# A change to a kernel

A Trainium2 kernel in raw Bass. Each change is traced through the code before it is run; then its result is given, and at the end why.

## The inputs

From the reference program:

~~~python
D_MODEL = 1024
BATCH = 1
SEQ = 512
DEPTH = 1
N_META = 16
DN_HEADS = 8
DN_HEAD_DIM = 128
DN_WIDTH = DN_HEADS * DN_HEAD_DIM
DN_CONV = 4
CHUNK = 64
SC_WIDTH = D_MODEL
SC_CONV = 3
D_FF = -(-8 * D_MODEL // (3 * 256)) * 256
EPS = 1e-6
PROJ_WIDTHS = (DN_WIDTH, DN_WIDTH, DN_WIDTH, DN_WIDTH, DN_HEADS, DN_HEADS,
               SC_WIDTH, SC_WIDTH, SC_WIDTH, D_MODEL, D_MODEL)
IN_WIDTH = sum(PROJ_WIDTHS)
kernel_name = "hybrid_gdn_shortconv_meta_block"
_drawn_inputs = setup_inputs
def setup_inputs(seed: int = 0) -> dict:
    key = jax.random.key(seed)
    ks = jax.random.split(key, 20)
    f32 = jnp.float32
    def nrm(k, shape, scale):
        return jax.random.normal(k, shape, f32) * scale
    def gain(k, shape):
        return 1.0 + 0.02 * jax.random.normal(k, shape, f32)
    dt = jnp.exp(jax.random.uniform(ks[5], (DEPTH, DN_HEADS), f32, np.log(1e-3), np.log(1e-1)))
    return {
        "x": nrm(ks[0], (BATCH, SEQ, D_MODEL), 1.0),
        "meta_tokens": nrm(ks[1], (N_META, D_MODEL), 1.0),
        "norm1": gain(ks[2], (DEPTH, D_MODEL)),
        "w_in": nrm(ks[3], (DEPTH, D_MODEL, IN_WIDTH), D_MODEL ** -0.5),
        "conv_qkv": nrm(ks[4], (DEPTH, DN_CONV, 3 * DN_WIDTH), DN_CONV ** -0.5),
        "a_log": jnp.log(jax.random.uniform(ks[6], (DEPTH, DN_HEADS), f32, 1.0, 16.0)),
        "dt_bias": dt + jnp.log(-jnp.expm1(-dt)),
        "o_norm": gain(ks[7], (DEPTH, DN_HEAD_DIM)),
        "w_dn_out": nrm(ks[8], (DEPTH, DN_WIDTH, D_MODEL), DN_WIDTH ** -0.5),
        "conv_sc": nrm(ks[9], (DEPTH, SC_CONV, SC_WIDTH), SC_CONV ** -0.5),
        "w_sc_out": nrm(ks[10], (DEPTH, SC_WIDTH, D_MODEL), SC_WIDTH ** -0.5),
        "w_o": nrm(ks[11], (DEPTH, D_MODEL, D_MODEL), D_MODEL ** -0.5),
        "norm2": gain(ks[12], (DEPTH, D_MODEL)),
        "w_gate_up": nrm(ks[13], (DEPTH, D_MODEL, 2 * D_FF), D_MODEL ** -0.5),
        "w_down": nrm(ks[14], (DEPTH, D_FF, D_MODEL), D_FF ** -0.5),
        "final_norm": gain(ks[15], (D_MODEL,)),
    }
def setup_inputs(seed=0):
    import zlib
    import numpy as np
    out = dict(_drawn_inputs(seed))
    spreads = {}
    factors = {'norm1': 2.668, 'o_norm': 28.74, 'norm2': 13.072, 'final_norm': 8.188}
    for name, (base, spread) in spreads.items():
        noise = np.random.default_rng([zlib.crc32(name.encode()), seed]).standard_normal(out[name].shape)
        drawn = base * np.exp(spread * noise) if base else spread * noise
        out[name] = __import__('jax').numpy.asarray(drawn.astype(out[name].dtype))
    for name, factor in factors.items():
        out[name] = (out[name] * factor).astype(out[name].dtype)
    return out
~~~

## The kernel

This version passes the check below. Parts that the changes do not touch are left out, as marked.

~~~python
from contextlib import ExitStack
import concourse.bass as bass
from concourse import mybir
D = 1024
T = 512
META = 16
L = META + T
HALF = L // 2
HEADS = 8
FF = 2816
KT = D // 128
FT = FF // 128
NJ = T // 128
EPS = 1e-6
LEVELS = [2, 4, 8, 16, 32, 64]
META_LEVELS = 3
WARM = 28
MASKED = LEVELS.index(32)
BLOCKS = [(kind, h) for h in range(HEADS) for kind in ("q", "k", "v", "z", "c", "u", "b")]
# ... lines 20 to 23 left out
MAIN = len(BLOCKS)
DOWN = FT * KT // 8
STREAM = MAIN + DOWN
AT = {b: n for n, b in enumerate(BLOCKS)}
# ... lines 28 to 33 stand in the diff
ROWS_AT = [7 * h + 2 for h in range(1, HEADS)]
NORM1, NORM2, NORMF = 0, 8, 16
CQKV = 24
CSC = CQKV + 24 * 4
# ... lines 38 to 41 left out
CI, CTRI, CREV, CLEV = 0, 1, 2, 3
# ... lines 43 to 53 left out
def hybrid_block_kernel(nc, h_t, w_stream, w_ba, small, consts, out):
# ... lines 55 to 59 left out
    with ctx:
        def sem(name):
            return ctx.enter_context(nc.semaphore(name))
        def sb(name, shape, dt=f32, where=ctx):
            return where.enter_context(nc.sbuf_tensor(name, shape, dt))
        bank = [ctx.enter_context(nc.psum_tensor(f"bank{i}", [128, 512], f32)) for i in range(8)]
        big = [bank[0:2], bank[2:4]]
        dbank = bank[4:8]
        cst = sb("cst", [128, NCONST, 128])
        ident, tri, rev = (cst[:, c, :] for c in (CI, CTRI, CREV))
# ... lines 70 to 77 left out
        og_hi = sb("og_hi", [128, KT, T], f32r)
        og_lo = sb("og_lo", [128, KT, T], f32r)
        mix_mem = ExitStack()
# ... lines 81 to 91 left out
        qkv = sb("qkv", [128, 3, L], f32, mix_mem)
        zs = sb("zs", [128, 2, T], f32, mix_mem)
        tile4 = [128, NJ, 128]
        xt = sb("xt", [128, 2, NJ, 128], f32, mix_mem)
        xd = sb("xd", tile4, f32, mix_mem)
        am = sb("am", tile4, f32, mix_mem)
        alev = sb("alev", [128, MASKED, NJ, 128], f32, mix_mem)
        tm = sb("tm", tile4, f32, mix_mem)
# ... lines 100 to 112 stand in the diff
        state = sb("state", [128, 128], f32, mix_mem)
        g = sb("g", [128, NJ + 1, HEADS], f32, mix_mem)
        ga1 = sb("ga1", [128, NJ + 1, HEADS], f32, mix_mem)
        ga2 = sb("ga2", [128, NJ + 1, HEADS], f32, mix_mem)
        beta = sb("beta", [128, NJ + 1, HEADS], f32, mix_mem)
        gc = sb("gc", [128, NJ + 1, HEADS], f32, mix_mem)
        erev = sb("erev", [128, NJ + 1, HEADS], f32, mix_mem)
        etot = sb("etot", [128, NJ, HEADS], f32, mix_mem)
        be = sb("be", [128, NJ, HEADS], f32, mix_mem)
        nea = sb("nea", [128, HEADS], f32, mix_mem)
        on_scaled = sb("on_scaled", [128, 1], f32, mix_mem)
# ... lines 124 to 132 left out
        mkdec = sb("mkdec", [META, 128], f32, mix_mem)
        mvb = sb("mvb", [META, 128], f32, mix_mem)
        mvnew = wba[0:META, :]
# ... lines 136 to 141 left out
        qsq = h_in[:, 2:4, 0:T]
# ... lines 143 to 145 left out
        split_mem = ExitStack()
        before = 2 * KT * L + 2 * KT * T + KT * L + 2 * (3 + L) + 2 * L + L + 2 * T + 3 * L + 2 * T
        sb("before_split", [128, before + 2 * T], f32, split_mem)
        sb("xd_split", tile4, f32, split_mem)
        k_lo = sb("k_lo", tile4, f32r, split_mem)
        sb("between_split", [128, MASKED, NJ, 128], f32, split_mem)
        k_hi = sb("k_hi", tile4, f32r, split_mem)
        sb("um_split", tile4, f32, split_mem)
        qo_hi = sb("qo_hi", tile4, f32r, split_mem)
        sb("kdec_split", tile4, f32, split_mem)
        sb("vb_split", tile4, f32, split_mem)
        sb("qdec_split", tile4, f32, split_mem)
        o_lo = sb("o_lo", tile4, f32r, split_mem)
        split_mem.close()
        ffn_mem = ctx.enter_context(ExitStack())
        f_hi = sb("f_hi", [128, FT, T], f32r, ffn_mem)
        f_lo = sb("f_lo", [128, FT, T], f32r, ffn_mem)
# ... lines 163 to 171 left out
        const_in, small_in, ba_in, h_again, stored = (sem(n) for n in ("const_in", "small_in", "ba_in", "h_again", "stored"))
        h_loaded = [sem(f"h_loaded{part}") for part in range(4)]
        w_in = [sem(f"w_in{slot}") for slot in range(3)]
        act_chain, dve_chain, pool_chain = sem("act_chain"), sem("dve_chain"), sem("pool_chain")
        ones_ready, ones_split, cleared, zeroed = (
            sem(n) for n in ("ones_ready", "ones_split", "cleared", "zeroed"))
# ... lines 178 to 184 left out
        ln_ready, g_ready, cums_done, exps_ready, tokens_ready = (
            sem(n) for n in ("ln_ready", "g_ready", "cums_done", "exps_ready", "tokens_ready"))
        raw_ready, conv_ready, qkv_ready, zs_ready, c_ready, c_used, ge_ready = (
            sem(n) for n in ("raw_ready", "conv_ready", "qkv_ready", "zs_ready", "c_ready", "c_used", "ge_ready"))
        yb_ready, ybhi_ready, yblo_ready, yblo_last, mixb_ready, dn_gated = (
            sem(n) for n in ("yb_ready", "ybhi_ready", "yblo_ready", "yblo_last", "mixb_ready", "dn_gated"))
        q_squared, k_squared, km_squared, k_split, k_sums = (
            sem(n) for n in ("q_squared", "k_squared", "km_squared", "k_split", "k_sums"))
        km_sums, km_copied, k_root, k_ready = (
            sem(n) for n in ("km_sums", "km_copied", "k_root", "k_ready"))
        gc_turned, rows_ready, rows_out, row_in, dif_ready, mx_ready, xd_ready, egc_ready = (
            sem(n) for n in ("gc_turned", "rows_ready", "rows_out", "row_in", "dif_ready", "mx_ready", "xd_ready", "egc_ready"))
        xb_ready, xt_ready, tm_set, v_turned, vb_ready = (
            sem(n) for n in ("xb_ready", "xt_ready", "tm_set", "v_turned", "vb_ready"))
        kk_done, mpre_done, k_turned, kd_ready, a_ready, ma_ready, mkv_ready = (
            sem(n) for n in ("kk_done", "mpre_done", "k_turned", "kd_ready", "a_ready", "ma_ready", "mkv_ready"))
        alev_ready, t_ready, u_ready, mt_ready, mt_turned, mu_ready, qk_done = (
            sem(n) for n in ("alev_ready", "t_ready", "u_ready", "mt_ready", "mt_turned", "mu_ready", "qk_done"))
        qkt_ready, qdec_ready, u_tap0 = (
# ... lines 204 to 211 stand in the diff
            sem(n) for n in ("h1_ready", "hnhi_ready", "hnlo_ready", "sqt_ready", "sqa_ready", "h_sums", "rs2_ready"))
        tg_ready, sg_ready, sg2_ready, f_ready, fhi_ready, flo_ready, h2_ready = (
            sem(n) for n in ("tg_ready", "sg_ready", "sg2_ready", "f_ready", "fhi_ready", "flo_ready", "h2_ready"))
        h2_squared, sqf_ready, last_sums, y_ready = (
            sem(n) for n in ("h2_squared", "sqf_ready", "last_sums", "y_ready"))
# ... lines 217 to 224 left out
        def flat(t):
            return t[:, :, :].rearrange("p j c -> p (j c)")
        def per_chunk(t, h, first=0, n=NJ):
# ... lines 228 to 263 left out
        def _(pool):
            chain = [0]
            def link(ins):
                chain[0] += 1
                ins.then_inc(pool_chain, 1)
                pool.wait_ge(pool_chain, chain[0])
            def mult(to, a, b):
                return nc.gpsimd.tensor_tensor(to, a, b, ALU.mult)
# ... lines 272 to 277 left out
            def split_weights(n, half):
# ... lines 279 to 282 left out
                nc.gpsimd.tensor_tensor(w_lo[:, n % 2, at], w_raw[:, n % 3, at], w_hi[:, n % 2, at].bitcast(f32),
                                        ALU.subtract).then_inc(wlo_ready, 1)
            split_weights(0, 0)
            split_weights(0, 1)
            for k in range(1, KT, 2):
                pool.wait_ge(xhi_ready, k + 1)
                nc.gpsimd.tensor_tensor(x_lo[:, k, :], xnf[k % 4], x_hi[:, k, :].bitcast(f32),
                                        ALU.subtract).then_inc(xlo_ready, 1)
            def level_mask(l):
                b = LEVELS[l]
# ... lines 293 to 300 stand in the diff
                        if step == 1:
                            pool.wait_ge(ma_ready, h + 1)
                            link(mult(mt[:, :], ma[:, :], cst[0:META, CLEV, 0:META]))
                            nc.gpsimd.tensor_tensor(mt[:, :], ident[0:META, 0:META], mt[:, :], ALU.subtract)
                            for l in range(META_LEVELS):
# ... lines 306 to 310 left out
                        if step == 3:
                            pool.wait_ge(conv_ready, 4 * h + 4)
                            level_mask(2)
                            pool.wait_ge(qkv_ready, 3 * h + 1)
                            pool.wait_ge(egc_ready, h + 1)
# ... lines 316 to 325 stand in the diff
                    pool.wait_ge(ybhi_ready, (0 if kind == "b" else KT) + m + 1)
                    nc.gpsimd.tensor_tensor(yb_lo[:, m, :], ybf, yb_hi[:, m, :].bitcast(f32), ALU.subtract).then_inc(yblo_ready, 1)
                if kind == "wo":
# ... lines 329 to 331 left out
                    else:
                        pool.wait_ge(sqa_ready, m)
                        nc.gpsimd.tensor_tensor(sqa[:, :], sqa[:, :], sqt[:, m % 2, :], ALU.add).then_inc(sqa_ready, 1)
                if kind == "up":
                    pool.wait_ge(fhi_ready, m + 1)
                    nc.gpsimd.tensor_tensor(f_lo[:, m, :], ff[:, :], f_hi[:, m, :].bitcast(f32), ALU.subtract).then_inc(flo_ready, 1)
# ... lines 338 to 356 left out
        def _(act):
            chain = [0]
            def link(ins):
                chain[0] += 1
                ins.then_inc(act_chain, 1)
                act.wait_ge(act_chain, chain[0])
            def copy(to, x):
                return nc.scalar.activation(to, x, ACT.Copy)
            def inverse_root(to, sums, scale, eps_column):
                link(nc.scalar.activation(to, sums, ACT.Ln, scale=scale, bias=eps[:, eps_column:eps_column + 1]))
                return nc.scalar.activation(to, to, ACT.Exp, scale=-0.5)
# ... lines 368 to 420 left out
            def decay_rows():
                act.wait_ge(gc_turned, 1)
                copy(gc_rows[:, META:L], dbank[3][0:HEADS, :])
                copy(gc_rows[:, 0:META], dbank[1][0:HEADS, 384:384 + META]).then_inc(rows_ready, 1)
# ... lines 425 to 435 left out
            def decay_factors(h):
                act.wait_ge(dif_ready, h + 1)
                nc.scalar.activation(mx[:, :], mx[:, :], ACT.Exp, scale=-1.0).then_inc(mx_ready, 1)
                xth = flat(xt[:, h % 2, :, :])
# ... lines 440 to 459 stand in the diff
                            nc.scalar.activation(dbank[2][:, 0:256].rearrange("p (a c) -> p a c", c=128),
                                                 ones.unsqueeze(1).broadcast_to([128, 2, 128]), ACT.Copy,
                                                 scale=0.0).then_inc(cleared, 1)
                        if step == 4:
                            act.wait_ge(mt_turned, h + 1)
                            copy(mu[:, :], dbank[0][0:META, 0:META]).then_inc(mu_ready, 1)
                        if 3 <= step <= 13 and step % 2:
                            l = (step - 3) // 2
                            b = LEVELS[l]
                            act.wait_ge(p_done, len(LEVELS) * h + l + 1)
# ... lines 470 to 474 left out
                            else:
                                for rows, second, at in level_blocks(b):
                                    ins = copy(pbx[rows, :, second], compact(dbank[1])[rows, :, at])
                            ins.then_inc(pb_ready, 1)
# ... lines 479 to 500 stand in the diff
                            if step == 20:
                                act.wait_ge(qkv_ready, 3 * nxt + 2)
                                nc.scalar.activation(sqm[:, :], qkv[:, 1, 0:META], ACT.Square).then_inc(km_squared, 1)
                            if step == 21:
                                act.wait_ge(qkv_ready, 3 * nxt + 2)
                                link(nc.scalar.activation(flat(am), qkv[:, 1, META:L], ACT.Square))
                                copy(flat(k_hi), flat(am)).then_inc(k_squared, 1)
                            if step == 24:
                                act.wait_ge(k_sums, nxt + 1)
                                act.wait_ge(km_copied, nxt + 1)
                                inverse_root(sqm[:, :], sqm[:, :], 1.0, 0)
                                inverse_root(flat(am), dbank[2][:, :], 1.0, 0).then_inc(k_root, 1)
# ... lines 513 to 524 stand in the diff
                act.wait_ge(block_done, n + 1)
                if kind in ("q", "k", "v"):
                    c = conv_number(kind, m)
# ... lines 528 to 535 left out
                    if kind == "q" and m:
                        act.wait_ge(qkv_ready, 3 * m)
                    if kind == "v":
                        act.wait_ge(qkv_ready, 3 * m + 1)
                    last = CQKV + 4 * (8 * ("q", "k", "v").index(kind) + m) + 3
                    for s in range(2):
                        nc.scalar.activation(cv[:, c % 2, s * HALF:(s + 1) * HALF], p[s][:, 0:HALF], ACT.Copy,
                                             scale=sm[:, last:last + 1])
# ... lines 544 to 569 left out
                if kind == "wo":
                    act.wait_ge(h1_ready, m + 1)
                    nc.scalar.activation(og_hi[:, m, :], h1[:, m, :], ACT.Copy,
                                         scale=sm[:, NORM2 + m:NORM2 + m + 1]).then_inc(hnhi_ready, 1)
# ... lines 574 to 594 left out
            for n in range(STREAM + 1):
# ... lines 596 to 613 left out
                if n == 1:
                    token_factors()
                if n == 2:
# ... lines 617 to 623 stand in the diff
                    m = DOWN_ENDS[n]
                    act.wait_ge(h2_ready, m + 1)
                    if m >= 2:
# ... lines 627 to 629 left out
            inverse_root(rs2[:, :], dbank[0][:, :], 1.0 / D, 0).then_inc(rs2_ready, 1)
        @block.vector
        def _(dve):
            chain = [0]
            def link(ins):
                chain[0] += 1
                ins.then_inc(dve_chain, 1)
                dve.wait_ge(dve_chain, chain[0])
            def mult(to, a, b):
                return nc.vector.tensor_tensor(to, a, b, ALU.mult)
# ... lines 640 to 647 left out
            for k in range(KT + 2):
# ... lines 649 to 653 left out
                if k >= 2 and k % 2 == 0:
                    dve.wait_ge(xhi_ready, k - 1)
                    nc.vector.tensor_tensor(x_lo[:, k - 2, :], xnf[(k - 2) % 4], x_hi[:, k - 2, :].bitcast(f32),
                                            ALU.subtract).then_inc(xlo_even, 1)
            dve.wait_ge(wba_hi_ready, 1)
            nc.vector.tensor_tensor(wba_lo[:, :, :].rearrange("p k c -> p (k c)"), wba[:, :],
                                    wba_hi[:, :, :].rearrange("p k c -> p (k c)").bitcast(f32), ALU.subtract).then_inc(wba_ready, 1)
            def token_factors():
# ... lines 662 to 665 left out
                nc.vector.tensor_tensor(ga1[:, :, :], ba[:, :, HEADS:16], dtb, ALU.add).then_inc(az_ready, 1)
# ... lines 667 to 669 left out
                link(nc.vector.tensor_scalar(nea[:, :], nea[:, :], -1.0, None, ALU.mult))
                dve.wait_ge(ln_ready, 1)
                link(nc.vector.tensor_scalar(ga1[:, :, :], ga1[:, :, :], 0.0, None, ALU.max))
                link(nc.vector.tensor_tensor(ga1[:, :, :], ga1[:, :, :], ga2[:, :, :], ALU.add))
# ... lines 674 to 689 stand in the diff
                            mult(flat(am), dbank[1][:, :], flat(am)).then_inc(a_ready, 1)
                            dve.wait_ge(a_ready, h + 1)
                            dve.wait_ge(tm_set, h + 1)
                            t = cols4(tm[:, :, :], 1, 0)
                            link(mult(t, cols4(am[:, :, :], 1, 0), const_cols(cst[:, CLEV, :], 1, 0)))
                            nc.vector.tensor_tensor(t, const_cols(ident, 1, 0), t, ALU.subtract).then_inc(t_ready, 1)
# ... lines 696 to 699 left out
                            nc.vector.tensor_scalar(mkdec[:, :], mbank[0:META, 0:128], erev[0:META, 0, h:h + 1], None, ALU.mult)
                            nc.vector.tensor_scalar(mvb[:, :], mbank[0:META, 128:256], beta[0:META, 0, h:h + 1], None,
                                                    ALU.mult).then_inc(mkv_ready, 1)
# ... lines 703 to 719 stand in the diff
                                nc.vector.tensor_tensor(u, u, mbank[0:META, 256:264].rearrange("p (g b) -> p g b", b=mb), ALU.subtract)
                            if 1 <= l < META_LEVELS:
                                t = cols(mt[:, :], mb, 0)
                                nc.vector.tensor_tensor(t, t, dbank[3][0:META, 256:264].rearrange("p (g b) -> p g b", b=mb), ALU.subtract)
                            if l >= MASKED:
                                for first, second, at in level_blocks(b):
                                    u = um[first, :, second]
                                    ins = nc.vector.tensor_tensor(u, u, compact(mbank)[first, :, at], ALU.subtract)
                                ins.then_inc(u_updated, 1)
                                if l < len(LEVELS) - 1:
                                    for first, second, at in level_blocks(b)[:1]:
                                        t = tm[second, :, first]
                                        ins = nc.vector.tensor_tensor(t, t, compact(dbank[3])[second, :, at], ALU.subtract)
                                    ins.then_inc(t_updated, 1)
                            else:
                                u = cols(flat(um), b, 1)
                                nc.vector.tensor_tensor(u, u, mbank[:, 0:256].rearrange("p (g b) -> p g b", b=b),
# ... lines 737 to 755 stand in the diff
                                dve.wait_ge(k_squared, nxt + 1)
                                low_part(k_lo, am, k_hi).then_inc(k_split, 1)
                            if step == 25:
# ... lines 759 to 767 stand in the diff
                                mult(xtn, xtn, all_chunks(tri)).then_inc(xt_ready, 1)
# ... lines 769 to 780 stand in the diff
                n = taps.shape[1] - 1
                for j in range(n):
                    xj = x[:, first_column + j:first_column + j + L]
                    ins = nc.vector.scalar_tensor_tensor(to, xj, taps[:, j:j + 1], to, ALU.mult, ALU.add)
# ... lines 785 to 788 left out
            def evacuate(n, kind, m):
# ... lines 790 to 796 left out
                if kind == "u":
# ... lines 798 to 811 left out
                    to, x = cv[:, c % 2, :], raw[:, c % 2, :]
# ... lines 813 to 887 left out
        def _(pe):
            def mm(o, w, x, start=True, stop=True):
                return nc.tensor.matmul(o, w, x, start=start, stop=stop)
# ... lines 891 to 921 left out
            def token_sums():
# ... lines 923 to 928 left out
                mm(dbank[1][0:META, 104:112], rev[0:META, 0:META], g[0:META, 0, :]).then_inc(cums_done, 1)
            def turn_decays():
# ... lines 931 to 933 left out
                nc.tensor.transpose(dbank[1][0:HEADS, 384:384 + META], gc[0:META, 0, :], ident[0:META, 0:META]).then_inc(gc_turned, 1)
            def spread_sums(o, high, low):
                mm(o[:, :], ones_r[:, :], high, stop=False)
                return mm(o[:, :], ones_r[:, :], low, start=False)
            def delta_steps():
                turn = nc.tensor.transpose
                c128 = [slice(128 * j, 128 * (j + 1)) for j in range(NJ)]
                c64 = [slice(64 * j, 64 * (j + 1)) for j in range(NJ)]
# ... lines 942 to 972 stand in the diff
                            done = len(LEVELS) * h + l
                            if l == 0:
                                pe.wait_ge(u_ready, h + 1)
                            else:
                                pe.wait_ge(u_updated, done)
# ... lines 978 to 981 left out
                            if l == 1:
                                pe.wait_ge(mu_ready, h + 1)
                            if 1 <= l <= META_LEVELS:
                                mm(dbank[1][0:META, 256:264], malev[:, l - 1, :], cols(mu[:, :], LEVELS[l - 1], 1))
                            for j in range(NJ):
                                if l < MASKED:
                                    for rows, at in tiles32:
                                        ins = mm(compact(dbank[1])[rows, j, at], alev[rows, l, j, rows],
                                                 cols(um[rows, j, rows], b, 1))
                                else:
# ... lines 992 to 997 stand in the diff
                            done = len(LEVELS) * h + l
# ... lines 999 to 1017 stand in the diff
                                pe.wait_ge(cleared, h + 1)
                            for j in range(NJ):
                                if l < MASKED:
# ... lines 1021 to 1023 left out
                                else:
                                    for first, second, at in level_blocks(b):
                                        ins = mm(compact(dbank[2])[first, j, at], tm[first, j, first], pbx[first, j, second])
                                    if l < len(LEVELS) - 1:
                                        for first, second, at in level_blocks(b)[:1]:
# ... lines 1029 to 1052 stand in the diff
                            ins = mm(dbank[3][:, c128[j]], vnew[:, :], xt[:, h % 2, j, :], start=False)
                            if j == NJ - 1:
                                ins.then_inc(o_done, 1)
                        if nxt < HEADS:
                            if step == 21:
                                if h >= 0:
                                    pe.wait_ge(vn_ready, NJ * (h + 1) - 1)
                                else:
                                    pe.wait_ge(tokens_ready, 1)
                                pe.wait_ge(km_squared, nxt + 1)
                                mm(dbank[1][:, 256:256 + META], ones, sqm[:, :]).then_inc(km_sums, 1)
                            if step == 23:
                                pe.wait_ge(km_copied, nxt + 1)
                                pe.wait_ge(k_split, nxt + 1)
# ... lines 1067 to 1077 stand in the diff
                                ins = turn(dbank[0][:, c128[j]], vh[:, tok[j]], ident)
                            ins.then_inc(v_turned, 1)
                        yield
            delta = delta_steps()
            for n, (kind, m) in enumerate(BLOCKS):
# ... lines 1083 to 1086 left out
                if kind == "dn":
                    pe.wait_ge(oglo_ready, KT)
# ... lines 1089 to 1189 left out
~~~

## The check

Each version is built for the chip and then run in the instruction-level simulator with its race detector on. The run must end, and the outputs must be finite and agree with the reference within bounds. A version can fail by a data race, a semaphore race, a deadlock, NaN or inf, wrong values, a read of memory that it has not written, or a refusal by the build. The simulator fills memory that was never written with NaN and refuses most reads of bytes that still belong to an earlier tile.

## Change 1, to the kernel above

~~~diff
--- before.py
+++ after.py
@@ -28,6 +28,7 @@
 WIDE = ("q", "k", "v", "c", "u")
 CONV = ("q", "k", "v", "u")
 STEPS = 28
+TRAIL = 8
 PRE = 20
 DELTA_FROM = 4
 DECAY = 18
@@ -100,13 +101,12 @@
         um = sb("um", tile4, f32, mix_mem)
         pb = h_in[:, KT - 4:KT, :].rearrange("p k l -> p (k l)")[:, 0:MASKED * T].rearrange(
             "p (l j c) -> p l j c", l=MASKED, c=128)
-        kbe = sb("kbe", tile4, f32, mix_mem)
+        sb("qo_room", tile4, f32, mix_mem)
         kdec = sb("kdec", tile4, f32, mix_mem)
         vb = sb("vb", tile4, f32, mix_mem)
         qdec = sb("qdec", tile4, f32, mix_mem)
-        nwt = sb("nwt", tile4, f32, mix_mem)
-        osq = nwt
-        pbx = nwt
+        osq = sb("osq", tile4, f32, mix_mem)
+        pbx = osq
         sqm = sb("sqm", [128, META], f32, mix_mem)
         ngc = sb("ngc", [128, NJ + 1, HEADS], f32, mix_mem)
         vnew = sb("vnew", [128, 128], f32, mix_mem)
@@ -204,8 +204,8 @@
             sem(n) for n in ("qkt_ready", "qdec_ready", "u_tap0"))
         p_done, pb_ready, du_done, u_updated, t_updated, mv_done, mv_ready = (
             sem(n) for n in ("p_done", "pb_ready", "du_done", "u_updated", "t_updated", "mv_done", "mv_ready"))
-        w_done, nwt_ready, vn_done, vn_ready, ds_done, state_ready, o_done = (
-            sem(n) for n in ("w_done", "nwt_ready", "vn_done", "vn_ready", "ds_done", "state_ready", "o_done"))
+        ms_done, ks_done, r_ready, vn_done, vn_ready, ds_done, state_ready, o_done = (
+            sem(n) for n in ("ms_done", "ks_done", "r_ready", "vn_done", "vn_ready", "ds_done", "state_ready", "o_done"))
         o_squared, o_added, o_high, o_split, o_sums, o_root, ogf_ready, oghi_ready, oglo_ready = (
             sem(n) for n in ("o_squared", "o_added", "o_high", "o_split", "o_sums", "o_root", "ogf_ready", "oghi_ready", "oglo_ready"))
         h1_ready, hnhi_ready, hnlo_ready, sqt_ready, sqa_ready, h_sums, rs2_ready = (
@@ -293,8 +293,15 @@
                 mult(cols4(alev[:, l, :, :], b, 0), cols4(am[:, :, :], b, 0),
                      const_cols(cst[:, CLEV + 1 + l, :], b, 0)).then_inc(alev_ready, 1)
             def delta_steps():
-                for h in range(-1, HEADS):
-                    for step in range(0 if h >= 0 else PRE, STEPS):
+                for h in range(-1, HEADS + 1):
+                    for step in range(0 if h >= 0 else PRE, STEPS if h < HEADS else TRAIL):
+                        if step == 7 and h >= 1:
+                            pool.wait_ge(oghi_ready, h)
+                            nc.gpsimd.tensor_tensor(og_lo[:, h - 1, :], flat(xd), og_hi[:, h - 1, :].bitcast(f32),
+                                                    ALU.subtract).then_inc(oglo_ready, 1)
+                        if h == HEADS:
+                            yield
+                            continue
                         if step == 0:
                             pool.wait_ge(a_ready, h + 1)
                             level_mask(0)
@@ -316,10 +323,6 @@
                             mult(flat(qdec), flat(eg), qkv[:, 0, META:L]).then_inc(qdec_ready, 1)
                         if step == 4:
                             level_mask(3)
-                        if step == 27 and h >= 0:
-                            pool.wait_ge(oghi_ready, h + 1)
-                            nc.gpsimd.tensor_tensor(og_lo[:, h, :], flat(xd), og_hi[:, h, :].bitcast(f32),
-                                                    ALU.subtract).then_inc(oglo_ready, 1)
                         yield
             def evacuate(n, kind, m):
                 if kind == "b" or kind == "dn" and m < KT - 1:
@@ -440,20 +443,28 @@
                 nc.scalar.activation(xth, xth, ACT.Exp, scale=-1.0).then_inc(xd_ready, 1)
                 nc.scalar.activation(flat(eg), gc_row[:, META:L], ACT.Exp).then_inc(egc_ready, 1)
             def delta_steps():
-                for h in range(-1, HEADS):
+                for h in range(-1, HEADS + 1):
                     nxt = h + 1
-                    for step in range(0 if h >= 0 else PRE, STEPS):
+                    for step in range(0 if h >= 0 else PRE, STEPS if h < HEADS else TRAIL):
+                        if step == 0 and h >= 1:
+                            act.wait_ge(o_sums, h)
+                            inverse_root(flat(osq), dbank[0][:, :], 1.0, 1).then_inc(o_root, 1)
+                        if step == 6 and h >= 1:
+                            act.wait_ge(ogf_ready, h)
+                            copy(og_hi[:, h - 1, :], flat(xd)).then_inc(oghi_ready, 1)
+                        if h == HEADS:
+                            yield
+                            continue
                         if h < 0 and step == 22:
                             act.wait_ge(rows_out, 16)
                             act.dma_start(gc_row, gc_dram[0:1, :].broadcast_to([128, L])).then_inc(row_in, 16)
                         if nxt < HEADS and step == (DECAY if h >= 0 else 24):
                             decay_gaps(nxt)
-                        if step == 1:
+                        if step == 8:
                             act.wait_ge(k_turned, h + 1)
-                            for to, factor, first in ((kbe, be, 0), (kdec, erev, 1)):
-                                for j in range(NJ):
-                                    ins = nc.scalar.activation(to[:, j, :], dbank[0][:, 128 * j:128 * (j + 1)], ACT.Copy,
-                                                               scale=factor[:, first + j, h:h + 1])
+                            for j in range(NJ):
+                                ins = nc.scalar.activation(kdec[:, j, :], dbank[0][:, 128 * j:128 * (j + 1)], ACT.Copy,
+                                                           scale=erev[:, 1 + j, h:h + 1])
                             ins.then_inc(kd_ready, 1)
                         if step == 2:
                             act.wait_ge(mkv_ready, h + 1)
@@ -479,22 +490,19 @@
                         if step == 4 + 2 * (META_LEVELS + 1):
                             act.wait_ge(mv_done, h + 1)
                             copy(mvnew, dbank[1][0:META, 256:384]).then_inc(mv_ready, 1)
-                        if step == 15:
-                            act.wait_ge(w_done, h + 1)
-                            nc.scalar.activation(flat(nwt), dbank[0][:, :], ACT.Copy, scale=-1.0).then_inc(nwt_ready, 1)
+                        if 15 <= step <= 24 and step % 3 == 0 and h >= 0:
+                            act.wait_ge(vn_done, NJ * h + (step - 15) // 3 + 1)
+                            copy(vnew[:, :], dbank[1][:, 0:128]).then_inc(vn_ready, 1)
                         if step == 21 and nxt < HEADS:
                             act.wait_ge(km_sums, nxt + 1)
                             copy(sqm[:, :], dbank[1][:, 256:256 + META]).then_inc(km_copied, 1)
-                        if 16 <= step <= 22 and step % 2 == 0 and h >= 0:
-                            act.wait_ge(vn_done, NJ * h + (step - 16) // 2 + 1)
-                            copy(vnew[:, :], dbank[1][:, 0:128]).then_inc(vn_ready, 1)
                         if step == 6:
                             nc.scalar.activation(qsq[:, h % 2, :], qkv[:, 0, META:L], ACT.Square,
                                                  scale=128 * float(EPS) ** 0.5).then_inc(q_squared, 1)
-                        if step == 24 and h >= 0:
+                        if step == 26 and h >= 0:
                             act.wait_ge(o_done, h + 1)
                             nc.scalar.activation(flat(osq), dbank[3][:, :], ACT.Square).then_inc(o_squared, 1)
-                        if step == 25 and h >= 0:
+                        if step == 27 and h >= 0:
                             act.wait_ge(o_added, h + 1)
                             copy(flat(qo_hi), flat(osq)).then_inc(o_high, 1)
                         if nxt < HEADS:
@@ -513,12 +521,6 @@
                             if step == 25:
                                 copy(cols4(tm[:, :, :], 1, 1), const_cols(ident, 1, 1)).then_inc(tm_set, 1)
                                 decay_factors(nxt)
-                        if h >= 0:
-                            if step == 27:
-                                act.wait_ge(o_sums, h + 1)
-                                inverse_root(flat(osq), dbank[2][:, :], 1.0, 1).then_inc(o_root, 1)
-                                act.wait_ge(ogf_ready, h + 1)
-                                copy(og_hi[:, h, :], flat(xd)).then_inc(oghi_ready, 1)
                         yield
             def evacuate(n, kind, m):
                 p = big[n % 2]
@@ -617,7 +619,7 @@
                     token_decays()
                 if n == 3:
                     decay_rows()
-                if n == AT["gb", 4]:
+                if n == AT["gb", 5]:
                     act.wait_ge(oglo_ready, HEADS)
                     act.dma_start(h1[:, :, :], h_t[:, :, META:L]).then_inc(h_again, 16)
                 if n in DOWN_ENDS:
@@ -674,16 +676,26 @@
                 mult(g[:, :, :], ga1[:, :, :], nea[:, :].unsqueeze(1).broadcast_to([128, NJ + 1, HEADS])).then_inc(g_ready, 1)
             def token_decays():
                 dve.wait_ge(exps_ready, 1)
-                mult(be[:, :, :], be[:, :, :], beta[:, 1:, :]).then_inc(tokens_ready, 1)
+                nc.vector.scalar_tensor_tensor(be[:, :, :], be[:, :, :], -1.0, beta[:, 1:, :], ALU.mult,
+                                               ALU.mult).then_inc(tokens_ready, 1)
             def low_part(low, x, high):
                 return nc.vector.tensor_tensor(flat(low), flat(x), flat(high).bitcast(f32), ALU.subtract)
             def delta_steps():
                 def chunks(t):
                     return t[:, :].rearrange("p (j c) -> p j c", c=128)
                 mbank = dbank[2]
-                for h in range(-1, HEADS):
+                for h in range(-1, HEADS + 1):
                     nxt = h + 1
-                    for step in range(0 if h >= 0 else PRE, STEPS):
+                    for step in range(0 if h >= 0 else PRE, STEPS if h < HEADS else TRAIL):
+                        if step == 5 and h >= 1:
+                            dve.wait_ge(o_root, h)
+                            link(nc.vector.scalar_tensor_tensor(flat(xd), dbank[3][:, :], on_scaled[:, 0:1], flat(osq), ALU.mult,
+                                                                ALU.mult))
+                            dve.wait_ge(zs_ready, h)
+                            mult(flat(xd), flat(xd), zs[:, (h - 1) % 2, :]).then_inc(ogf_ready, 1)
+                        if h == HEADS:
+                            yield
+                            continue
                         if step == 0:
                             dve.wait_ge(kk_done, h + 1)
                             dve.wait_ge(xb_ready, h + 1)
@@ -703,17 +715,15 @@
                         if step == 1:
                             dve.wait_ge(t_ready, h + 1)
                             nc.vector.transpose(flat(um), flat(tm)).then_inc(u_ready, 1)
-                        if step == 2:
+                        if step == 3:
                             dve.wait_ge(qk_done, h + 1)
                             dve.wait_ge(xt_ready, h + 1)
                             xth = flat(xt[:, h % 2, :, :])
-                            mult(xth, dbank[3][:, :], xth).then_inc(qkt_ready, 1)
+                            mult(xth, dbank[0][:, :], xth).then_inc(qkt_ready, 1)
                         if 4 <= step <= 14 and step % 2 == 0:
                             l = (step - 4) // 2
                             b = LEVELS[l]
                             dve.wait_ge(du_done, len(LEVELS) * h + l + 1)
-                            if l == META_LEVELS + 2:
-                                nc.vector.tensor_copy(state[:, :], mbank[:, 256:384]).then_inc(state_ready, 1)
                             if 1 <= l <= META_LEVELS:
                                 mb = LEVELS[l - 1]
                                 u = cols(mu[:, :], mb, 1)
@@ -737,19 +747,21 @@
                                                         ALU.subtract).then_inc(u_updated, 1)
                                 dve.wait_ge(u_updated, len(LEVELS) * h + l + 1)
                                 nc.vector.transpose(flat(tm), flat(um)).then_inc(t_updated, 1)
-                        if 17 <= step <= 21 and step % 2 and h >= 0:
-                            j = (step - 17) // 2
+                        if step == 13 and h >= 0:
+                            dve.wait_ge(ms_done, h + 1)
+                            nc.vector.tensor_copy(state[:, :], mbank[:, 256:384]).then_inc(state_ready, 1)
+                        if 14 <= step <= 23 and step % 3 == 2 and h >= 0:
+                            j = (step - 14) // 3
+                            dve.wait_ge(vb_ready, h + 1)
+                            dve.wait_ge(ks_done, NJ * h + j + 1)
+                            nc.vector.scalar_tensor_tensor(vb[:, j, :], dbank[0][:, 128 * j:128 * (j + 1)], be[:, j, h:h + 1],
+                                                           vb[:, j, :], ALU.mult, ALU.add).then_inc(r_ready, 1)
+                        if 16 <= step <= 22 and step % 3 == 1 and h >= 0:
+                            j = (step - 16) // 3
                             dve.wait_ge(ds_done, (NJ - 1) * h + j + 1)
                             dve.wait_ge(state_ready, NJ * h + j + 1)
                             nc.vector.scalar_tensor_tensor(state[:, :], state[:, :], etot[:, j, h:h + 1], mbank[:, 0:128],
                                                            ALU.mult, ALU.add).then_inc(state_ready, 1)
-                        if step == 24 and h >= 0:
-                            dve.wait_ge(o_squared, h + 1)
-                            dve.wait_ge(q_squared, h + 1)
-                            nc.vector.tensor_tensor(flat(osq), flat(osq), qsq[:, h % 2, :], ALU.add).then_inc(o_added, 1)
-                        if step == 25 and h >= 0 and nxt == HEADS:
-                            dve.wait_ge(o_high, h + 1)
-                            low_part(o_lo, osq, qo_hi).then_inc(o_split, 1)
                         if nxt < HEADS:
                             xtn = xt[:, nxt % 2, :, :]
                             if step == 22:
@@ -759,9 +771,6 @@
                                 dve.wait_ge(k_root, nxt + 1)
                                 mult(qkv[:, 1, 0:META], qkv[:, 1, 0:META], sqm[:, :])
                                 mult(qkv[:, 1, META:L], qkv[:, 1, META:L], flat(am)).then_inc(k_ready, 1)
-                                if h >= 0:
-                                    dve.wait_ge(o_high, h + 1)
-                                    low_part(o_lo, osq, qo_hi).then_inc(o_split, 1)
                                 dve.wait_ge(xd_ready, nxt + 1)
                                 dve.wait_ge(k_ready, nxt + 1)
                                 mult(am[:, :, :], xtn, per_chunk(beta, nxt, 1)).then_inc(xb_ready, 1)
@@ -769,12 +778,13 @@
                             if step == 26:
                                 dve.wait_ge(v_turned, nxt + 1)
                                 mult(vb[:, :, :], chunks(dbank[0]), per_chunk(beta, nxt, 1)).then_inc(vb_ready, 1)
+                        if step == 26 and h >= 0:
+                            dve.wait_ge(o_squared, h + 1)
+                            dve.wait_ge(q_squared, h + 1)
+                            nc.vector.tensor_tensor(flat(osq), flat(osq), qsq[:, h % 2, :], ALU.add).then_inc(o_added, 1)
                         if step == 27 and h >= 0:
-                            dve.wait_ge(o_root, h + 1)
-                            link(nc.vector.scalar_tensor_tensor(flat(xd), dbank[3][:, :], on_scaled[:, 0:1], flat(osq), ALU.mult,
-                                                                ALU.mult))
-                            dve.wait_ge(zs_ready, h + 1)
-                            mult(flat(xd), flat(xd), zs[:, h % 2, :]).then_inc(ogf_ready, 1)
+                            dve.wait_ge(o_high, h + 1)
+                            low_part(o_lo, osq, qo_hi).then_inc(o_split, 1)
                         yield
             def convolve(c, first_column, taps):
                 to, x = cv[:, c % 2, :], raw[:, c % 2, :]
@@ -942,31 +952,40 @@
                 tiles32 = [(slice(32 * i, 32 * (i + 1)), slice(16 * i, 16 * (i + 1))) for i in range(4)]
                 tok = [slice(META + 128 * j, META + 128 * (j + 1)) for j in range(NJ)]
                 qh, kh, vh = qkv[:, 0, :], qkv[:, 1, :], qkv[:, 2, :]
-                for h in range(-1, HEADS):
+                for h in range(-1, HEADS + 1):
                     nxt = h + 1
-                    for step in range(0 if h >= 0 else PRE, STEPS):
+                    for step in range(0 if h >= 0 else PRE, STEPS if h < HEADS else TRAIL):
+                        if h == HEADS:
+                            if step == 0:
+                                pe.wait_ge(o_split, h)
+                                spread_sums(dbank[0], flat(qo_hi), flat(o_lo)).then_inc(o_sums, 1)
+                            yield
+                            continue
                         if step == 0:
                             pe.wait_ge(k_ready, h + 1)
                             pe.wait_ge(egc_ready, h + 1)
                             for j in range(NJ):
                                 ins = mm(dbank[1][:, c128[j]], kh[:, tok[j]], kh[:, tok[j]])
                             ins.then_inc(kk_done, 1)
-                            if h:
-                                pe.wait_ge(o_root, h)
                             turn(dbank[2][:, 0:128], kh[:, 0:128], ident)
                             turn(dbank[2][:, 128:256], vh[:, 0:128], ident)
                             mm(dbank[2][0:META, 256:272], kh[:, 0:META], kh[:, 0:META]).then_inc(mpre_done, 1)
                             pe.wait_ge(vb_ready, h + 1)
+                            if h:
+                                pe.wait_ge(o_split, h)
+                                spread_sums(dbank[0], flat(qo_hi), flat(o_lo)).then_inc(o_sums, 1)
+                        if step == 2:
+                            pe.wait_ge(qkv_ready, 3 * h + 1)
+                            if h:
+                                pe.wait_ge(o_root, h)
+                            for j in range(NJ):
+                                ins = mm(dbank[0][:, c128[j]], kh[:, tok[j]], qh[:, tok[j]])
+                            ins.then_inc(qk_done, 1)
+                        if step == 7:
+                            pe.wait_ge(mu_ready, h + 1)
                             for j in range(NJ):
                                 ins = turn(dbank[0][:, c128[j]], kh[:, tok[j]], ident)
                             ins.then_inc(k_turned, 1)
-                        if step == 1:
-                            pe.wait_ge(qkv_ready, 3 * h + 1)
-                            if h:
-                                pe.wait_ge(ogf_ready, h)
-                            for j in range(NJ):
-                                ins = mm(dbank[3][:, c128[j]], kh[:, tok[j]], qh[:, tok[j]])
-                            ins.then_inc(qk_done, 1)
                         if 3 <= step <= 13 and step % 2:
                             l = (step - 3) // 2
                             b = LEVELS[l]
@@ -992,6 +1011,8 @@
                                     for first, second, at in level_blocks(b):
                                         ins = mm(compact(dbank[1])[first, j, at], am[second, j, first], um[second, j, second])
                             ins.then_inc(p_done, 1)
+                            if l == META_LEVELS + 2:
+                                mm(dbank[2][:, 256:384], mkdec[:, :], mvnew).then_inc(ms_done, 1)
                         if 4 <= step <= 14 and step % 2 == 0:
                             l = (step - 4) // 2
                             b = LEVELS[l]
@@ -999,19 +1020,19 @@
                             pe.wait_ge(pb_ready, done + 1)
                             if l == 0:
                                 pe.wait_ge(mt_ready, h + 1)
-                                pe.wait_ge(kd_ready, h + 1)
+                                pe.wait_ge(qkt_ready, h + 1)
                                 mm(dbank[0][0:META, 0:META], mt[:, :], ident[0:META, 0:META]).then_inc(mt_turned, 1)
                                 pe.wait_ge(mkv_ready, h + 1)
                             else:
                                 pe.wait_ge(t_updated, (len(LEVELS) - 1) * h + l)
+                            if l == META_LEVELS + 2:
+                                pe.wait_ge(state_ready, NJ * h + 1)
                             if l == META_LEVELS + 1:
                                 mm(dbank[1][0:META, 256:384], mu[:, :], mvb[:, :]).then_inc(mv_done, 1)
-                            if l == META_LEVELS + 2:
-                                mm(dbank[2][:, 256:384], mkdec[:, :], mvnew)
                             if 1 <= l <= META_LEVELS:
                                 mm(dbank[2][0:META, 256:264], mt[:, :], cols(mpb[:, l - 1, :], LEVELS[l - 1], 1))
-                            if l == 1:
-                                pe.wait_ge(qkt_ready, h + 1)
+                            if l == 1 and h:
+                                pe.wait_ge(ogf_ready, h)
                             if 1 <= l < META_LEVELS:
                                 mm(dbank[3][0:META, 256:264], mpb[:, l - 1, :], cols(mt[:, :], LEVELS[l - 1], 0))
                             if l == 0:
@@ -1029,24 +1050,24 @@
                                             ins = mm(compact(dbank[3])[second, j, at], pbx[first, j, second],
                                                      tm[first, j, first])
                             ins.then_inc(du_done, 1)
-                        if step == 15:
-                            pe.wait_ge(u_updated, len(LEVELS) * (h + 1))
-                            for j in range(NJ):
-                                ins = mm(dbank[0][:, c128[j]], kbe[:, j, :], um[:, j, :])
-                            ins.then_inc(w_done, 1)
-                        if 16 <= step <= 22 and step % 2 == 0 and h >= 0:
-                            j = (step - 16) // 2
+                        if 14 <= step <= 23 and step % 3 == 2 and h >= 0:
+                            j = (step - 14) // 3
                             if j == 0:
-                                pe.wait_ge(nwt_ready, h + 1)
+                                pe.wait_ge(kd_ready, h + 1)
                                 pe.wait_ge(qdec_ready, h + 1)
+                            pe.wait_ge(state_ready, NJ * h + j + 1)
+                            mm(dbank[0][:, c128[j]], kh[:, tok[j]], state[:, :]).then_inc(ks_done, 1)
+                            mm(dbank[3][:, c128[j]], state[:, :], qdec[:, j, :], stop=False)
+                        if 15 <= step <= 24 and step % 3 == 0 and h >= 0:
+                            j = (step - 15) // 3
+                            if j == 0:
+                                pe.wait_ge(u_updated, len(LEVELS) * (h + 1))
                             if j == NJ - 1 and nxt < HEADS:
                                 pe.wait_ge(km_copied, nxt + 1)
-                            pe.wait_ge(state_ready, NJ * h + j + 1)
-                            mm(dbank[1][:, 0:128], um[:, j, :], vb[:, j, :], stop=False)
-                            mm(dbank[1][:, 0:128], nwt[:, j, :], state[:, :], start=False).then_inc(vn_done, 1)
-                            mm(dbank[3][:, c128[j]], state[:, :], qdec[:, j, :], stop=False)
-                        if 17 <= step <= 23 and step % 2 and h >= 0:
-                            j = (step - 17) // 2
+                            pe.wait_ge(r_ready, NJ * h + j + 1)
+                            mm(dbank[1][:, 0:128], um[:, j, :], vb[:, j, :]).then_inc(vn_done, 1)
+                        if 16 <= step <= 25 and step % 3 == 1 and h >= 0:
+                            j = (step - 16) // 3
                             pe.wait_ge(vn_ready, NJ * h + j + 1)
                             if j < NJ - 1:
                                 mm(dbank[2][:, 0:128], kdec[:, j, :], vnew[:, :]).then_inc(ds_done, 1)
@@ -1067,11 +1088,6 @@
                                 if h >= 0:
                                     pe.wait_ge(state_ready, NJ * (h + 1))
                                 spread_sums(dbank[2], flat(k_hi), flat(k_lo)).then_inc(k_sums, 1)
-                        if step == 26 and h >= 0:
-                            pe.wait_ge(o_split, h + 1)
-                            if nxt < HEADS:
-                                pe.wait_ge(k_root, nxt + 1)
-                            spread_sums(dbank[2], flat(qo_hi), flat(o_lo)).then_inc(o_sums, 1)
                         if step == 24 and nxt < HEADS:
                             pe.wait_ge(qkv_ready, 3 * nxt + 3)
                             for j in range(NJ):
~~~

### Trace

**Step 1. The diff in order.**
- Constants: `TRAIL = 8` is new.
- Buffers: `kbe` becomes the unnamed `qo_room`. `nwt` goes, `osq` takes its place, and `pbx = osq`.
- Semaphores: `w_done` and `nwt_ready` go. `ms_done`, `ks_done` and `r_ready` arrive.
- Pool: a trailing pass is added, and `og_lo` moves from step 27 to step 7 of the next pass.
- Act: `o_root` moves to step 0 and `og_hi` to step 6 of the next pass. `kdec` moves from step 1 to step 8, `vnew` copies to steps 15, 18, 21, 24, and `osq` work to 26 and 27.
- Act DMA: the `h1` load moves from `AT["gb", 4]` to `AT["gb", 5]`.
- Vector: `be` is negated, `xd` moves to step 5, and `qkt` reads `dbank[0]` at step 3. The state copy is at 13, the new residual into `vb` at 14, 17, 20, 23, and state updates at 16, 19, 22.
- PE: the output sums go to `dbank[0]` at step 0, qk to `dbank[0]` at step 2, and k transposes to step 7. `ms` is at 13, the new `kh`-by-`state` product at 14, 17, 20, 23, vn at 15 to 24, and ds/o at 16 to 25.

**Step 2. Layout.** Does `o_lo` still fall where it should? The `mix_mem` order is xd, am, alev, tm, um, `qo_room`, kdec, vb, qdec, `osq`. The split view has `qo_hi` after `um_split` and `o_lo` after `qdec_split`. So `qo_hi` lies on `qo_room` and `o_lo` on `osq`; the latter subtracts elementwise in place over one range. The sizes are unchanged.

**Step 3. `osq` against `pbx`.** PE reads `o_lo` at step 0, and Act rewrites `osq` after `o_sums`. Vector reads it at step 5. `pbx` is first written at Act step 11, after Act's step 6 `act.wait_ge(ogf_ready, h)`. PE's last `pbx` read is at step 14; the next `osq` write waits `o_done`. Both directions are closed.

**Step 4. `dbank[0]`.** The sums wait `vb_ready` h+1, after Vector read the v transposes. qk waits `o_root` h. The mt transpose waits `qkt_ready`, the k transposes wait `mu_ready`, and the first `ks` waits `kd_ready`. For j=1, PE waits `state_ready` 4h+2, which depends on ds 0, `vn_ready` 0, `vn_done` 0 and `r_ready` 0, so Vector has left the bank. The v transposes at step 24 follow the j=3 wait on `r_ready` 4h+4. No two engines meet there.

**Step 5. `dbank[1]`, `dbank[2]`, `dbank[3]`.** Does `ms` collide with Vector in bank 2? At step 13 PE has waited `u_updated` 6h+5, and step 14's product waits `state_ready` 4h+1, after the copy. The `mv_ready` wait that `mvnew` needs is in no printed line; the only place left for it is before the step-13 product, in left-out lines 978 to 981. The `o_root` wait removed before the step-0 transposes is covered by `k_ready`, which follows Act's read of bank 2.

In bank 3, level 1 waits `ogf_ready` h. Output group j starts at 14+3j and ends at 16+3j, so no later start clears an open group; the Trainium skill's PSUM page says such a start would clear the bits of the whole bank. In bank 1, Act step 21 copies vn j=2 before waiting `km_sums`, and PE's j=3 waits `km_copied`.

**Step 6. The new operand `kh`.** The added line is `mm(dbank[0][:, c128[j]], kh[:, tok[j]], state[:, :])`, with `kh = qkv[:, 1, :]`. Its earlier uses were at steps 0 and 1 only. Now it is read at 14, 17, 20 and 23. Whose k is in those bytes then?

`qkv = sb("qkv", [128, 3, L], ...)` has one slot for k, with no index by head. Act at step 20 of head h waits `qkv_ready, 3 * nxt + 2` and squares `qkv[:, 1, 0:META]`. At step 21 it squares `qkv[:, 1, META:L]`. Those must be the k of head h+1, written over head h's k.

**Step 7. Run h=0.** Act step 20 waits `qkv_ready` 5, head 1's k, and raises `km_squared` to 1+1=2 in count for nxt=1. PE step 21 waits `km_squared` 2. PE step 23 then reads `kh[:, tok[3]]`, columns 400 to 527, of head 1's k before normalisation. On every schedule the j=3 product of head 0 uses the wrong key. The same holds for a middle head, h=3 (`qkv_ready` 14). Head 7 has no successor and is spared. So a fault is certain; its first form remains.

**Step 8. Is the overwrite ordered against the other reads?** The lines that write `qkv` are left out. The only semaphores named in the chain are `raw_ready`, `conv_ready` and `qkv_ready`, which suggests a single activation from `cv` on Act.

With seven blocks per head and 28 steps, four steps fall to a block, and k of head h+1 arrives while head h is in its teens. Suppose Act writes between its steps 15 and 18. `ks` j=1 is released through `vn_ready` 0, raised at Act step 15, and is first known finished to Act at step 18 through `vn_done` 1. Nothing holds the write away from that read. Between 18 and 20 the same happens with j=2, and between 12 and 15 with j=0.

No added line makes a k writer wait on `ks_done`; its only waiter is Vector. If Vector were the writer, a place between r 0 and the state update at 16 would be ordered, leaving only wrong numbers.

**Step 9. Remaining places.** `vb` is updated in place, and PE reads it after `r_ready`. Its next overwrite waits `v_turned`, issued after vn j=3; the skill's TensorE page has matmuls completing in program order. The `be` sign gives beta·v − be·(kS), as the residual needs. Each `zs` slot is next used two heads later, after Act's own `ogf_ready` wait. Whether `AT["gb", 5]` falls after the trailing steps depends on left-out `BLOCKS` lines.

**Step 10. Weighing.** The certain fault is that `kh` outlives its single slot. The next head's k should be stored with nothing separating it from the PE's `ks` reads, so the race detector should report it during head 0, before any output is compared. If the hidden writer sits at an ordered point, the result is finite wrong values. A deadlock at the moved `h1` load is a remote third.

Verdict before the run: it fails with a data race (chance of passing: 4 in 100).

### Result

The version failed with a data race.

~~~text
RaceCondition: Single-core race (core 0)
READ(qkv) without proper synchronization with prior op WRITE(qkv) which is Activation instruction #130, but this READ is only synchronized with Activation instructions through #125.
Prior Instruction I-1929 : ACT Activation wait:S[q_squared]>=1 out=[dt.float32@qkv_set+528:[[1584, 128], [1, 528]]] in=[dt.float32@cv_set+528:[[1056, 128], [1, 528]], 0, 1, 0] func=ActivationFunctionType.Silu  update:S[qkv_ready]++1
Current Instruction I-6256 :  PE Matmult wait:S[state_ready]>=2 out=[dt.float32@bank4_set+128:[[512, 128], [1, 128]]] in=[dt.float32@state_set:[[128, 128], [1, 128]], dt.float32@qkv_set+672:[[1584, 128], [1, 128]]] start_tensor_calc=True stop_tensor_calc=True tile_size=(128, 128) tile_position=(0, 0)  update:S[ks_done]++1
~~~

## Trying a fix

Steps 6 to 8 of the trace found this fault. `qkv_set+672` is 528 + META + 128, so the PE read is `kh[:, tok[1]]` in the `ks` product that waits `state_ready` 2. `I-1929` writes head 1's k into slot 1. PE knows Activation only through #125, before that write, #130.

~~~diff
--- before.py
+++ after.py
@@ -102,5 +102,5 @@
         pb = h_in[:, KT - 4:KT, :].rearrange("p k l -> p (k l)")[:, 0:MASKED * T].rearrange(
             "p (l j c) -> p l j c", l=MASKED, c=128)
-        sb("qo_room", tile4, f32, mix_mem)
+        kbe = sb("kbe", tile4, f32, mix_mem)
         kdec = sb("kdec", tile4, f32, mix_mem)
         vb = sb("vb", tile4, f32, mix_mem)
@@ -461,4 +461,7 @@
                         if nxt < HEADS and step == (DECAY if h >= 0 else 24):
                             decay_gaps(nxt)
+                        if step == 1:
+                            act.wait_ge(k_ready, h + 1)
+                            copy(flat(kbe), qkv[:, 1, META:L])
                         if step == 8:
                             act.wait_ge(k_turned, h + 1)
@@ -1057,5 +1060,5 @@
                                 pe.wait_ge(qdec_ready, h + 1)
                             pe.wait_ge(state_ready, NJ * h + j + 1)
-                            mm(dbank[0][:, c128[j]], kh[:, tok[j]], state[:, :]).then_inc(ks_done, 1)
+                            mm(dbank[0][:, c128[j]], kbe[:, j, :], state[:, :]).then_inc(ks_done, 1)
                             mm(dbank[3][:, c128[j]], state[:, :], qdec[:, j, :], stop=False)
                         if 15 <= step <= 24 and step % 3 == 0 and h >= 0:
~~~

Act copies normalised k at step 1, after `k_ready` and its own `o_sums` wait, so the earlier `qo_hi` readers are finished. PE's `kd_ready` wait follows the copy. The next `qo_hi` write waits `o_added`, behind `o_done` and all four `ks` reads. No space or semaphore is added. The next k write waits on `q_squared`, raised at Act step 6, after the Act copy. The main risk is a hidden later fault, such as the moved `h1` load or a left-out wait on `mv_ready`. Chance of passing: 77 in 100.

The patched version passed the check.

The run confirms the placement: `kbe` holds head h's normalised k for all four `ks` products, and no hidden fault showed in the check. The patched version was not run on a chip. The patch cures the fault, because the late reads leave the reused slot. It gives up no part of the change, but adds one Activation copy per head. The doubts about `h1` and `mv_ready` rested on left-out lines. A wait alone that holds the k write until all the `ks` reads are finished would be no remedy: PE waits `km_squared` for the next head, which needs the new k, at step 21, before the `ks` read of step 23.

## Why change 1 failed

The rule, from the message and the code: a read on one engine and a later overwrite of the same bytes by another must be ordered by a wait, directly or through a chain of waits. Before the change, `kh` was read in steps 0 and 1, and Activation's later `p_done` waits followed those reads. The added product reads after them. Its `ks_done` is waited on only by Vector, and Activation first learns through `vn_done`, at its step 18, that the `ks` read of j=1 is finished. The k write of the message comes before that wait.

A chip is harmed: PE waits `km_squared` for head 1 at step 21, so the step-23 read takes head 1's k (not run).

The trace in hindsight. The forecast was right. Step 6 decided it, and step 8 named the very pair: the write falling between Activation steps 15 and 18, against `ks` j=1. Step 7's certain wrong key stands: `qkv_ready` 5, `km_squared` 2, columns 400 to 527.

Two statements are false. Step 8 says "The only semaphores named in the chain are `raw_ready`, `conv_ready` and `qkv_ready`"; the message shows the k write waiting on `q_squared`. Step 8 also has a write "between 12 and 15" race with j=0. Before that read PE waits `pb_ready` 6h+6, raised at Activation step 13, so a write between 12 and 13 is ordered before the read and gives only a wrong key.

Step 8's pace of "four steps" to a block and its Activation writer were guesses from left-out lines; the message confirms the writer. The place of the `mv_ready` wait in step 5, the `zs` reuse in step 9 and the `AT["gb", 5]` doubt rest on left-out lines too. The patched version leaves those places alone and passes the check.

To carry over. When a change moves or adds a read of a single-slot buffer to a later point in a pipelined loop, find when the next trip overwrites that slot and which wait of the writer, direct or through other engines, covers the new read.
